# A change to a kernel

A Trainium2 kernel in Tile. Each change is traced through the code before it is run; then its result is given, and at the end why.

## The inputs

From the reference program:

~~~python
D_MODEL = 1024
BATCH = 1
SEQ = 256
DEPTH = 1
CTX_LEN = 256
GRID_W = 64
EPS = 1e-6
N_MOD = 9
D_FF = 2816
M_HEADS = 4
M_HD = 128
M_W = M_HEADS * M_HD
CONV_W = 3
CHUNK = 128
POOL_WINDOWS = (2, 4, 8, 16)
POOL_GROUPS = len(POOL_WINDOWS)
POOL_W = 512
POOL_GW = POOL_W // POOL_GROUPS
MIX_W = M_W + POOL_W
M_COLS = 3 * M_W + 4 * M_HEADS
IN_COLS = M_COLS + POOL_W
DEPTH_2 = 2
CHUNK_2 = 64
Q_BLOCK = 128
N_BRANCHES = 3
BRANCH_WIDTH = 512
SB_HEADS = 8
SB_HEAD_DIM = BRANCH_WIDTH // SB_HEADS
CONV_CHANNELS = BRANCH_WIDTH
CONV_WIDTH = 31
GLA_HEADS = 4
GLA_KEY_DIM = BRANCH_WIDTH // 2
GLA_VALUE_DIM = BRANCH_WIDTH
GLA_HEAD_K = GLA_KEY_DIM // GLA_HEADS
GLA_HEAD_V = GLA_VALUE_DIM // GLA_HEADS
GLA_GATE_RANK = 16
GLA_GATE_TAU = 16.0
NORM_EPS = 1e-6
IN_WIDTHS = (
    BRANCH_WIDTH, BRANCH_WIDTH, BRANCH_WIDTH,
    2 * CONV_CHANNELS,
    GLA_KEY_DIM, GLA_KEY_DIM, GLA_VALUE_DIM,
    GLA_VALUE_DIM,
    GLA_GATE_RANK,
    N_BRANCHES * D_MODEL,
)
def setup_inputs(seed=0):
    out = dict(first_inputs(seed))
    for name, value in second_inputs(seed + 1).items():
        if name != "x":
            out[name + "_2"] = value
    return out
def setup_inputs(seed=0):
    import zlib
    import numpy as np
    out = dict(_drawn_inputs(seed))
    spreads = {}
    factors = {'conv_b': 3.141,
     'i_bias': 6.059,
     'head_norm': 2.898,
     'conv_ln_b_2': 5.466,
     'gla_b_alpha_2': 8.0}
    for name, (base, spread) in spreads.items():
        noise = np.random.default_rng([zlib.crc32(name.encode()), seed]).standard_normal(out[name].shape)
        drawn = base * np.exp(spread * noise) if base else spread * noise
        out[name] = __import__('jax').numpy.asarray(drawn.astype(out[name].dtype))
    for name, factor in factors.items():
        out[name] = (out[name] * factor).astype(out[name].dtype)
    return out
~~~

## The kernel

This version passes the check below. Parts that the changes do not touch are left out, as marked.

~~~python
# ... lines 1 to 5 stand in the diff
F32 = mybir.dt.float32
F32R = mybir.dt.float32r
AF = mybir.ActivationFunctionType
ALU = mybir.AluOpType
PSUM = bass.MemoryType.PSUM
P = 128
D = 1024
KD = 8
NF = 22
HD = 512
NEG = -1.0e30
PIECE = 1024
NA = 16
C_ID, C_TRI, C_NEG, C_GT, C_MEAN, C_IND, C_END = 0, 128, 256, 384, 512, 640, 642
class Builder:
    def __init__(self, ctx, tc, nc, a):
        self.ctx, self.tc, self.nc, self.a = ctx, tc, nc, a
        self.cst = ctx.enter_context(tc.tile_pool(name="cst", bufs=1))
        self.b2 = None
        self.last_norm = None
        self.pair = []
# ... lines 27 to 36 stand in the diff
        t = (pool or self.cst).tile(shape, F32, name="l_" + name)
        self.nc.sync.dma_start(out=t, in_=self.a[name] if src is None else src)
        return t
    def bank(self, tag="s"):
        return self.pp.tile([P, HD], F32, tag=tag, name="ps" + tag)
    def pieces(self, ctx, n):
        self.wh = ctx.enter_context(self.tc.tile_pool(name="wh", bufs=n, side="right", reuse_waits="tile"))
    def chunk(self, src, n, w):
        raw = self.wp.tile([P, PIECE], F32, tag="raw", name="raw")
        r = raw[:, :n * w].rearrange("p (a b) -> p a b", b=w)
        self.last_dma = self.nc.sync.dma_start(out=r, in_=src)
        return r
# ... lines 49 to 52 left out
    def split(self, src, n, w, pool=None, slots=None):
        out = []
        m = PIECE // w
        for j0 in range(0, n, m):
            nr = min(m, n - j0)
            raw = self.chunk(src[:, j0:j0 + nr], nr, w)
            if slots:
                hi, lo = slots.pop(0)
            else:
                hi, lo = [(pool or self.wh).tile([P, PIECE], F32R, tag=q, name=q) for q in ("hi", "lo")]
            h, l = [q[:, :nr * w].rearrange("p (a b) -> p a b", b=w) for q in (hi, lo)]
            self.hilo(h, l, raw)
            out += [(h[:, i], l[:, i]) for i in range(nr)]
        return out
    def mm3(self, out, st, mv, first, last):
        mm = self.nc.tensor.matmul
        mm(out=out, lhsT=st[0], rhs=mv[0], start=first, stop=False)
        mm(out=out, lhsT=st[0], rhs=mv[1], start=False, stop=False)
# ... lines 71 to 77 stand in the diff
        nc.vector.tensor_scalar(out=m[:, :width], in0=ss, scalar1=c / n, scalar2=c * 1e-6,
                                op0=ALU.mult, op1=ALU.add)
        r = self.sm.tile([P, 4], F32, tag="rs", name="rs")
        nc.gpsimd.tensor_tensor(out=r[:, :width], in0=m[:, :width], in1=self.mhalf[:, :width],
                                op=ALU.pow)
        return r[:, :width]
    def sq(self, src, acc, scale=1.0):
        j = self.sm.tile([P, HD], F32, tag="junk", bufs=1, name="junk")
        self.nc.scalar.activation(out=j[:, :src.shape[-1]], in_=src, func=AF.Square, scale=scale, accum_out=acc)
    def sq_half(self, src, ss, hf, c=1.0):
        self.sq(src, ss[:, hf:hf + 1], 1.0 / (32.0 * c))
        if hf == 0:
            self.nc.vector.tensor_scalar(out=ss[:, 0:1], in0=ss[:, 0:1], scalar1=1e-6 / (c * c), scalar2=None, op0=ALU.add)
    def rstd2(self, ss):
        m = self.sm.tile([P, 4], F32, tag="ms", name="ms")[:, 0:1]
        self.nc.vector.tensor_tensor(out=m, in0=ss[:, 0:1], in1=ss[:, 1:2], op=ALU.add)
# ... lines 94 to 96 left out
    def transposes(self, ps, src, n):
        for i in range(n):
            b = slice(i * P, i * P + P)
            self.nc.tensor.transpose(ps[:, b], src[:, b], self.ident)
# ... lines 101 to 103 left out
    def stats(self, z, hf, ss, grow, c):
        self.sq_half(z, ss, hf, c)
        if self.b2:
            y = self.b2.tile([P, HD], F32, tag="yz", bufs=4, name="yz")
        elif hf == 0:
            if not self.pair:
                t = self.md.tile([P, D], F32, tag="mraw", bufs=2, name="yz")
                self.pair = [t[:, HD:], t[:, :HD]]
            y = self.pair.pop()
        else:
            y = self.sm.tile([P, HD], F32, tag="y", bufs=3, name="yz")
        self.nc.vector.tensor_tensor(out=y, in0=z, in1=grow[:, hf * HD:hf * HD + HD], op=ALU.mult)
        return y
    def residual(self, y, ss, x, norm=True, gpre=None):
# ... lines 118 to 120 left out
        hs = (slice(0, HD), slice(HD, D))
        for hf, s in enumerate(hs):
            nc.vector.scalar_tensor_tensor(out=x[:, s], in0=y[hf], scalar=r, in1=x[:, s],
                                           op0=ALU.mult, op1=ALU.add)
# ... lines 125 to 129 left out
        if self.b2 is None:
            y = [self.mp.tile([P, HD], F32, tag="xs", bufs=2, name="xs") for _ in hs]
        for hf, s in enumerate(hs):
# ... lines 133 to 145 left out
    def pre_g(self, y, h, t):
        for hf in range(2):
# ... lines 148 to 150 left out
            ks = slice(4 * hf, 4 * hf + 4)
            ts = slice(t * P, t * P + P)
            self.hilo(h[0][:, ks, ts], h[1][:, ks, ts], v)
    def pre_mod(self, xs, A, S, i, h, t):
        for hf in range(2):
            ps = self.bank()
            self.transposes(ps, xs[hf], 4)
            v = ps.rearrange("p (k t) -> p k t", t=P)
            ks = slice(4 * hf, 4 * hf + 4)
            ts = slice(t * P, t * P + P)
            tmp = self.sm.tile([P, 4, P], F32, tag="y", bufs=3, name="tmp")
            for q in range(4):
                k = 4 * hf + q
                self.affine(hf, tmp[:, q], v[:, q], A, S, k, i)
            self.hilo(h[0][:, ks, ts], h[1][:, ks, ts], tmp)
    def affine(self, on_dve, out, src, A, S, k, i):
        nc = self.nc
        sc, sh = A[:, k, i:i + 1], S[:, k, i:i + 1]
        if on_dve:
            nc.vector.tensor_scalar(out=out, in0=src, scalar1=sc, scalar2=sh, op0=ALU.mult, op1=ALU.add)
        else:
# ... lines 172 to 177 stand in the diff
            tmp = self.sm.tile([P, HD], F32, tag="y", bufs=3, name="tmp")
            for i in (1, 0):
                c = slice(256 * (1 - i), 256 * (2 - i))
                self.affine(k % 2, tmp[:, c], ps[:, c], A, S, k, i)
            self.hilo(h[0][:, k], h[1][:, k], tmp)
    def ffn_a(self, pool, wa, h, T, side=iter(()), rate=1, late=None, wx=None):
        fs = range(2 if late else 4 if wx else 0, NF)
        def room():
            out = []
            for tag, n in ([("ga", NA), ("gb", NF - NA)] if T > 256 else [("g", NF)]):
                hi, lo = [pool.tile([P, n, T], F32R, tag=tag + q, name=tag + q) for q in ("_hi", "_lo")]
                out += [(hi[:, f], lo[:, f]) for f in range(n)]
            return out, hi, lo
        if wx:
            g, ghi, glo = room()
            w = []
            for gu, p in enumerate((None, wx)):
                with (self.tc.issue_after(self.first_norm.ins) if gu else ExitStack()):
                    w.append([x for c in range(2) for x in
                              self.split(wa[2 * gu + c].rearrange("p (k j) n -> p k (j n)", j=4), 4, HD, p)])
            for t in range(2):
                ts = slice(t * P, t * P + P)
                ps = [self.bank("g") for _ in range(2)]
                for gu in range(2):
                    for k in range(KD):
                        if gu and k == 4:
                            self.flush()
                        self.mm3(ps[gu], [h[0][:, k, ts], h[1][:, k, ts]], w[gu][k], k == 0, k == KD - 1)
                gt = self.silu_mul(ps, HD)
                pt = self.bank()
                self.transposes(pt, gt, 4)
# ... lines 209 to 229 stand in the diff
            for gu in range(2):
                for k in range(KD):
                    self.mm3(ps[gu], w[KD * gu + k], [h[0][:, k], h[1][:, k]], k == 0, k == KD - 1)
                if rate > 1:
                    next(side, None)
            self.gated(ps, g[f], T)
            for _ in range(1 if rate == 1 else rate - 2):
                next(side, None)
        for _ in side:
            pass
        return g
    def silu_mul(self, ps, T):
        nc = self.nc
        sg = self.sm.tile([P, HD], F32, tag="y", bufs=3, name="y")
        nc.scalar.activation(out=sg[:, :T], in_=ps[0], func=AF.Silu)
        g = self.sm.tile([P, HD], F32, tag="y", bufs=3, name="g")
# ... lines 246 to 249 left out
    def down(self, wb, s, nf, NT, tail, grow, c, done, pool=None, slots=None):
# ... lines 251 to 253 left out
        while nt < len(steps) and sum(n for _, _, n in steps[-nt - 1:]) <= tail:
            nt += 1
        z = [[None, None] for _ in range(NT)]
        ss = [self.sm.tile([P, 2], F32, tag=f"ss{t}", name="ss") for t in range(NT)]
        def run(t, hf, f, n, w):
            if f == 0:
                z[t][hf] = self.bank("s" if NT == 4 and hf else "g")
            ts = slice(t * P, t * P + P)
            for q in range(n):
                self.mm3(z[t][hf], [v[:, ts] for v in s[f + q]], w[q], f + q == 0, f + q == nf - 1)
# ... lines 264 to 269 left out
        def get(hf, f, n, slots):
            return hf, f, n, self.split(wb[hf][:, f:f + n], n, HD, pool, slots)
        for st in steps[:len(steps) - nt]:
            w = get(*st, None)
            for t in range(NT):
                run(t, *w)
        if callable(slots):
            slots = slots()
        ws = [get(*st, slots) for st in steps[len(steps) - nt:]]
        for t in range(NT):
            for i, w in enumerate(ws):
# ... lines 281 to 307 stand in the diff
    def mod_sums(self, blk, accs):
        nc = self.nc
        for k in range(KD):
            c = self.md.tile([P, D], F32, tag="mraw", bufs=2, name="mraw")
            nc.sync.dma_start(out=c, in_=self.a["wmod"][blk // 3, :, k])
            for i, acc in enumerate(accs):
                sc = self.sT[:, k, i:i + 1]
                if k == 0:
                    nc.vector.tensor_scalar(out=acc, in0=c, scalar1=sc, scalar2=None, op0=ALU.mult)
# ... lines 317 to 333 stand in the diff
            if j:
                self.one_plus(dst[:, :, :n], g, slice(0, KD))
    def mod_rows(self, g, tiles):
        nc = self.nc
        yield from self.mod_sums(3 * g + 2, tiles)
        for hf in range(2):
            s = slice(hf * HD, hf * HD + HD)
            b = self.sm.tile([P, HD], F32, tag="y", bufs=3, name="brow")
            nc.sync.dma_start(out=b[0:1], in_=self.a["bgate"][g:g + 1, s])
            for t in tiles:
                nc.vector.tensor_tensor(out=t[0:1, s], in0=t[0:1, s], in1=b[0:1], op=ALU.add)
            pss = []
            for t in tiles:
                hi, lo = [self.sm.tile([P, HD], F32R, tag="y", bufs=3, name="row" + q) for q in "hl"]
                self.hilo(hi, lo, t[:, s])
                pss.append(self.bank())
                nc.tensor.matmul(out=pss[-1], lhsT=self.nones, rhs=hi, start=True, stop=False)
                nc.tensor.matmul(out=pss[-1], lhsT=self.nones, rhs=lo, start=False, stop=True)
            npo = self.sm.tile([P, HD], F32, tag="y", bufs=3, name="npo")
            nc.sync.dma_start(out=npo, in_=self.a["npost1"][g:g + 1, s].to_broadcast([P, HD]))
            for t, ps in zip(tiles, pss):
                nc.vector.scalar_tensor_tensor(out=t[:, s], in0=ps, scalar=-1.0, in1=npo, op0=ALU.mult, op1=ALU.mult)
            yield
    def block1(self):
        nc, tc, a = self.nc, self.tc, self.a
# ... lines 359 to 366 stand in the diff
        self.mp = st.enter_context(tc.tile_pool(name="mp", bufs=1))
        st2 = ExitStack()
# ... lines 369 to 374 stand in the diff
        stg = ExitStack()
        gp = stg.enter_context(tc.tile_pool(name="gp", bufs=1))
        self.md = stg.enter_context(tc.tile_pool(name="md", bufs=1))
        for q in ("_hi", "_lo"):
            gp.tile([P, NF - NA, 512], F32R, tag="gb" + q, name="first")
        xs = gp.tile([P, 4, D], F32, tag="ga_hi", name="xs")
        for t in range(4):
            s2 = self.sm.tile([P, 2], F32, tag="s2", name="s2")
# ... lines 383 to 392 stand in the diff
        with stg:
            def mods():
                with tc.issue_after(self.last_dma.ins):
                    self.scb = [self.bcast("gr0%d" % i, a["cc"][i:i + 1], self.mp) for i in range(2)]
                    for t in self.scb:
                        nc.scalar.activation(out=t, in_=t, func=AF.Silu)
                    g1 = self.mod_cols(1, 2)
                    for _ in range(2):
                        next(g1)
                        yield
                yield from g1
                yield from self.mod_cols(2, 1)
                rows.extend(self.mp.tile([P, D], F32, tag="gr0%d" % i, name="grow") for i in range(2))
                yield from self.mod_rows(0, rows[:2])
# ... lines 407 to 413 stand in the diff
                i = 0 if t >= 2 else 1
                xs = self.residual(z, ss, toks[t])
                self.pending.append(lambda: self.pre_mod(xs, A1, S1, i, h, t))
            def room():
                free.extend(self.slots(gp.tile([P, 8192], F32R, tag="ga_hi", name="wxh")) +
                            self.slots(gp.tile([P, 6144], F32R, tag="ga_lo", name="wxl")))
                return free
            free = []
            self.down(a["fb0"], g, NF, 4, 6, [grc0, grc0, grx0, grx0], 0.5, done, None, room)
            w = self.split(a["wi1"][0], KD, HD, None, free)
            vps = []
            for t in range(4):
# ... lines 426 to 428 left out
                for k in range(KD):
                    ts = slice(t * P, t * P + P)
                    self.mm3(vps[t], [h[0][:, k, ts], h[1][:, k, ts]], w[k], k == 0, k == KD - 1)
# ... lines 432 to 434 left out
        with tc.tile_pool(name="m1", bufs=1) as mp1, tc.tile_pool(name="m1r", bufs=2) as mr1:
            mix = self.mixer1(hp, mp1, mr1, h, vps)
        self.open_b2()
        def done(t, z, ss):
            xs = self.residual(z, ss, self.x[t])
            self.pending.append(lambda: self.pre_mod(xs, A2, S2, 0, h, t))
        h = self.new_h(self.b2, 256)
        with tc.tile_pool(name="wx1", bufs=1, reuse_waits="tile") as wx:
# ... lines 443 to 446 left out
        grx2 = self.b2.tile([P, D], F32, tag="grow", name="grow")
        with tc.tile_pool(name="md", bufs=2, reuse_waits="tile") as self.md:
# ... lines 449 to 451 left out
    def ffn(self, i, h, grow, nxt, side=iter(())):
        with ExitStack() as st:
            gp = st.enter_context(self.tc.tile_pool(name="g2", bufs=1, reuse_waits="tile"))
            wx = st.enter_context(self.tc.tile_pool(name="wx", bufs=6, reuse_waits="tile"))
            g = self.ffn_a(gp, self.a["fa%d" % i], h, 256, side, wx=wx)
            h = self.new_h(self.b2, 256) if nxt else None
            self.down(self.a["fb%d" % i], g, NF, 2, 10, [grow, grow], 0.5, self.chain2(nxt, grow, h), wx)
        return h
    def chain2(self, nxt, grow, h):
        gpre = None
        if nxt:
            gpre = self.bcast("gpre", self.a["npre2"][nxt[0], nxt[1]:nxt[1] + 1], self.b2)
        def done(t, z, ss):
            r = self.residual(z, ss, self.x[t], nxt is not None, gpre)
            if nxt:
# ... lines 467 to 470 left out
    def bcast(self, name, src, pool, n=D):
        t = pool.tile([P, n], F32, tag=name, name=name)
        self.nc.sync.dma_start(out=t, in_=src.to_broadcast([P, n]))
        return t
    def dump(self, name, tiles):
        if name in self.a:
            for t, s in enumerate(tiles):
                self.nc.sync.dma_start(out=self.a[name][t * P:(t + 1) * P], in_=s)
    def mixer1(self, hp, mp, mr, h, vps):
        nc, tc, a = self.nc, self.tc, self.a
        mm = nc.tensor.matmul
        LAT = slice(256, 512)
        ALL = slice(0, 512)
        hk = lambda k, s: [h[0][:, k, s], h[1][:, k, s]]
        cw = self.load("conv1_w", [P, 4, 3], mp)
        cb = self.load("conv1_b", [P, 4], mp)
        wq = mp.tile([P, 4, P], F32, tag="wq", name="wq")
        nc.sync.dma_start(out=wq, in_=a["wq1"])
        wk = self.load("wk1", [P, 4, P], mp)
        gb = self.load("gbias", [P, 1], mp)
        mk = self.load("masks1", [P, 2 * P], mp)
# ... lines 492 to 496 left out
        qT = self.mp.tile([P, D], F32, tag="cx0", name="qT").rearrange("p (h t) -> p h t", h=4)
        kT = self.mp.tile([P, D], F32, tag="cx1", name="kT").rearrange("p (h t) -> p h t", h=4)
        kn = mp.tile([P, 4, 4, P], F32, tag="kn", name="kn")
        og = self.mp.tile([P, D], F32, tag="gr00", name="og").rearrange("p (t e) -> p t e", t=2)
        up = mp.tile([P, 2, HD], F32, name="u_pool")
        hn = self.bcast("hn", a["hnorm"], mp, HD)
        psc = self.load("poolsc", [P, 4], mp)
        mix = [t[:, :, 0:256] for t in h]
        def natural(grp, toks, evac):
            w = self.split(a["wi1"][grp], KD, HD)
            for t in toks:
                ps = self.bank("g")
                for k in range(KD):
                    self.mm3(ps, hk(k, slice(t * P, t * P + P)), w[k], k == 0, k == KD - 1)
                evac(t, ps)
                yield
        def main():
            wg = self.split(a["wg1"], KD, P)
            for t in range(4):
                nc.scalar.copy(out=v1[:, t, :, 0:128], in_=vps[t].rearrange("p (h e) -> p h e", h=4))
                yield
            pg = self.bank("g")
            for k in range(KD):
                self.mm3(pg, wg[k], hk(k, ALL), k == 0, k == KD - 1)
            for q in range(2):
                b0 = 64 * q
                nc.vector.tensor_scalar(out=IF[0:32, q], in0=pg[b0:b0 + 32], scalar1=gb[b0:b0 + 32],
                                        scalar2=None, op0=ALU.add)
                nc.vector.tensor_scalar(
                    out=IF[32:64, q].rearrange("p (s t) -> p s t", s=2),
                    in0=pg[b0 + 32:b0 + 64].rearrange("p (s t) -> p s t", s=2)[:, :, ::-1],
                    scalar1=gb[b0 + 32:b0 + 64], scalar2=None, op0=ALU.add)
            yield
            for m in range(4):
                w = self.split(a["wi1u"][m // 2][:, 8 * (m % 2):8 * (m % 2) + 8], KD, P)
                ps = self.bank("g")
                for k in range(KD):
                    self.mm3(ps, w[k], hk(k, ALL), k == 0, k == KD - 1)
                conv_head(m, ps)
                yield
        def rest():
            yield from natural(2, (2, 3), lambda t, ps: nc.scalar.copy(out=up[:, t - 2], in_=ps))
            yield from pool()
            with tc.issue_after(lasts[-1].ins):
                yield from natural(1, (2, 3), lambda t, ps: nc.scalar.activation(
                    out=og[:, t - 2], in_=ps, func=AF.Tanh, scale=0.5))
        def conv_head(m, ps):
            u = mr.tile([P, 2, 258], F32, tag="A", name="upad")
            nc.gpsimd.memset(u[:, :, 0:1], 0.0)
            nc.gpsimd.memset(u[:, :, 257:258], 0.0)
            nc.scalar.copy(out=u[:, :, 1:257], in_=ps.rearrange("p (s t) -> p s t", s=2))
            acc = mr.tile([P, 2, 256], F32, tag="B", name="cacc")
            nc.vector.tensor_scalar(out=acc, in0=u[:, :, 0:256], scalar1=cw[:, m, 0:1],
                                    scalar2=cb[:, m:m + 1], op0=ALU.mult, op1=ALU.add)
            for j in (1, 2):
                nc.vector.scalar_tensor_tensor(out=acc, in0=u[:, :, j:j + 256], scalar=cw[:, m, j:j + 1],
                                               in1=acc, op0=ALU.mult, op1=ALU.add)
            u = mr.tile([P, 512], F32, tag="uT", bufs=1, name="uT")
            a2 = acc.rearrange("p s t -> p (s t)")
            with tc.issue_after(lasts[-1].ins):
                nc.scalar.activation(out=u, in_=a2, func=AF.Tanh, scale=0.5)
            nc.vector.scalar_tensor_tensor(out=u, in0=u, scalar=1.0, in1=a2, op0=ALU.add, op1=ALU.mult)
# ... lines 559 to 568 left out
        def mlstm():
# ... lines 570 to 577 left out
            nc.vector.scalar_tensor_tensor(out=t1, in0=Fg, scalar=0.0, in1=t0, op0=ALU.min, op1=ALU.subtract)
            b = mp.tile([64, 512], F32, name="bcum")
            nc.vector.tensor_tensor_scan(out=b, data0=rst[:, 0], data1=t1, initial=0.0,
                                         op0=ALU.mult, op1=ALU.add)
            e = t1
            nc.vector.tensor_tensor(out=e, in0=Ig, in1=b, op=ALU.subtract)
            M = t0.rearrange("p (c t) -> p c t", c=4)
            nc.vector.tensor_tensor_scan(out=t0, data0=rst[:, 1], data1=e, initial=NEG,
                                         op0=ALU.add, op1=ALU.max)
# ... lines 587 to 589 left out
            for c in range(4):
                nc.vector.tensor_scalar(out=M[:, c], in0=M[:, c], scalar1=m[:, c:c + 1], scalar2=None, op0=ALU.max)
                nc.vector.tensor_tensor(out=m[:, c + 1:c + 2], in0=b3[:, c, 127:128], in1=M[:, c, 127:128], op=ALU.add)
# ... lines 593 to 596 left out
            nc.vector.tensor_tensor(out=rs[:, 2:4].rearrange("p s (c t) -> p (s c) t", c=2),
                                    in0=e.rearrange("p (c t) -> p c t", c=4),
                                    in1=M[:, :, 127:128].to_broadcast([64, 4, P]), op=ALU.subtract)
            nc.vector.tensor_tensor(out=rs[:, 4].rearrange("p (c t) -> p c t", c=2),
                                    in0=m[:, 2:4, None].to_broadcast([64, 2, P]), in1=M[:, 2:4], op=ALU.subtract)
            nc.vector.scalar_tensor_tensor(out=rs[:, 5], in0=b[:, LAT], scalar=-1.0, in1=Mf[:, LAT],
                                           op0=ALU.mult, op1=ALU.subtract)
            ao = mp.tile([64, 4], F32, name="ao")
            nc.vector.tensor_tensor(out=ao, in0=m[:, 0:4], in1=M[:, :, 127], op=ALU.subtract)
# ... lines 606 to 613 left out
            nc.scalar.copy(out=rn[32:64], in_=rs[32:64, :, ::-1])
# ... lines 615 to 637 left out
            for hd in range(4):
# ... lines 639 to 658 left out
                pss = {}
# ... lines 660 to 713 left out
            for c in range(2):
# ... lines 715 to 721 left out
                hi, lo = mix[0][:, 4:8, cs], mix[1][:, 4:8, cs]
# ... lines 723 to 736 left out
                dT = mr.tile([P, 2, 258], F32, tag="A", name="dT")[:, 0, :256]
# ... lines 738 to 748 left out
    def block2(self, l, h, last):
# ... lines 750 to 753 left out
        with tc.tile_pool(name="m2", bufs=1) as mp, tc.tile_pool(name="m2r", bufs=2) as mr:
# ... lines 755 to 765 left out
    def mixer2(self, l, mp, mr, h):
# ... lines 767 to 774 left out
        wn, ws = a["w2n"][l], a["w2s"][l]
# ... lines 776 to 795 left out
        def natural(col, n, evac, tmajor=False):
            pv = [self.bank("g")[:, :n] for _ in range(2)]
            src = wn[:, KD * col:KD * (col + n)].rearrange("p (k n) -> p k n", n=n)
# ... lines 799 to 887 left out
        def stick():
# ... lines 889 to 891 left out
            def first(i, q):
                sp = mr.tile([P, 384], F32, tag="sp", name="sp")
                ex = mr.tile([P, 384], F32, tag="ex", bufs=3, name="ex")
# ... lines 895 to 901 left out
                nc.vector.scalar_tensor_tensor(out=sp, in0=ps[:, :384], scalar=0.0, in1=ex, op0=ALU.max, op1=ALU.add)
                return i, q, ps, sp, ex
            def second(i, q, ps, sp, ex):
                mm(out=ps[:, :384], lhsT=self.cc[:, C_TRI:C_TRI + P], rhs=sp, start=False, stop=False,
                   skip_group_check=True)
                mm(out=ps[:, P:256], lhsT=self.cc[:, C_NEG:C_NEG + P], rhs=sp[:, 256:384], start=False, stop=True,
# ... lines 908 to 913 left out
                for q in range(2):
                    hs = slice((2 * i + q) * 64, (2 * i + q) * 64 + 64)
# ... lines 916 to 930 left out
        def linear():
            Ss = [[mp.tile([P, 256], F32, tag=f"S{n}{p}", name="S") for p in range(2)] for n in range(2)]
# ... lines 933 to 936 left out
            for t in range(2):
# ... lines 938 to 942 left out
                nc.vector.tensor_tensor(out=la, in0=ps, in1=bal, op=ALU.add)
# ... lines 944 to 946 left out
                nc.vector.scalar_tensor_tensor(out=la, in0=la, scalar=0.0, in1=l1, op0=ALU.min, op1=ALU.subtract)
                lds.append((la, l2))
            yield
            for t, (la, l2) in enumerate(lds):
                ps = self.bank()
                mm(out=ps[:, :256], lhsT=self.cc[:, C_GT:C_GT + P], rhs=la, start=True, stop=True)
                for p in range(2):
                    mm(out=ps[:, 256 + 2 * p:258 + 2 * p], lhsT=la[:, p * P:p * P + P],
                       rhs=self.cc[:, C_IND:C_IND + 2], start=True, stop=True)
# ... lines 956 to 962 left out
            for t in range(2):
                po = self.bank()
                for n in range(2):
                    kd = mr.tile([P, 256], F32, tag="kd", name="kd")
                    nc.vector.scalar_tensor_tensor(out=kd, in0=gk[:, t], scalar=self.cc[:, C_IND + n:C_IND + n + 1],
                                                   in1=lds[t], op0=ALU.mult, op1=ALU.mult)
                    cur, old = Ss[n], Ss[1 - n]
                    for p in range(2):
# ... lines 971 to 973 left out
                        for q in range(2):
                            rr, cs = slice(64 * q, 64 * q + 64), slice(P * q, P * q + P)
                            nc.vector.scalar_tensor_tensor(out=cur[p][rr, cs], in0=old[p][rr, cs],
                                                           scalar=lams[t][rr, p, n:n + 1], in1=ps[rr, cs],
                                                           op0=ALU.mult, op1=ALU.add)
# ... lines 979 to 986 left out
                for hd in range(4):
                    hs = slice(hd * P, hd * P + P)
# ... lines 989 to 993 left out
        with ExitStack() as after:
            for ins in lasts.values():
                after.enter_context(tc.issue_after(ins.ins))
            for dh in range(2):
                gs = slice(4 * dh, 4 * dh + 4)
                nc.scalar.activation(out=gt[:, gs], in_=gt[:, gs], func=AF.Tanh, scale=0.5)
                if dh == 0:
# ... lines 1001 to 1008 left out
                    for t in range(2):
# ... lines 1010 to 1012 left out
                        ts = slice(t * P, t * P + P)
                        self.hilo(br[2][0][:, :, ts], br[2][1][:, :, ts], ps.rearrange("p (k t) -> p k t", t=P))
                    nc.scalar.activation(out=gt[:, 16:20], in_=gt[:, 16:20], func=AF.Tanh, scale=0.5)
                else:
                    for g in (1, 2):
                        gs = slice(8 * g + 4, 8 * g + 8)
                        nc.scalar.activation(out=gt[:, gs], in_=gt[:, gs], func=AF.Tanh, scale=0.5)
        mT = (mp.tile([P, KD, 256], F32R, tag="qz", name="mg_hi"), mp.tile([P, KD, 256], F32R, tag="gs", name="mg_lo"))
        for dh in range(2):
            acc = mp.tile([P, 4, 256], F32, tag="macc", name="macc")
            for g in range(3):
                w = self.split(a["wbr"][l, g, dh], 4, HD)
                for i in range(4):
                    k = 4 * dh + i
                    ms = slice(i * P, i * P + P)
                    ps = self.bank("g")[:, :256]
                    for q in range(4):
                        self.mm3(ps, [w[q][0][:, ms], w[q][1][:, ms]], [br[g][0][:, q], br[g][1][:, q]], q == 0, q == 3)
                    dst = acc[:, i]
                    if g:
                        dst = mr.tile([P, 256], F32, tag="mtmp", name="mtmp")
                    nc.vector.scalar_tensor_tensor(out=dst, in0=gt[:, 8 * g + k], scalar=1.0, in1=ps,
                                                   op0=ALU.add, op1=ALU.mult)
                    if g:
                        nc.vector.tensor_tensor(out=acc[:, i], in0=acc[:, i], in1=dst, op=ALU.add)
                    if g == 2:
                        nc.scalar.activation(out=mT[0][:, k], in_=acc[:, i], func=AF.Copy, scale=0.5)
                        nc.vector.scalar_tensor_tensor(out=mT[1][:, k], in0=acc[:, i], scalar=0.5,
                                                       in1=mT[0][:, k].bitcast(F32), op0=ALU.mult, op1=ALU.subtract)
        return mT
    def interleave(self, main, sides):
        live = list(sides)
        def step(i):
            for sd in list(live):
                st, gen, rate = sd
                if i is None or st <= i:
                    for _ in range(rate):
                        try:
                            next(gen)
# ... lines 1052 to 1054 left out
        for i, _ in enumerate(main):
# ... lines 1056 to 1058 left out
    def open_b2(self):
        self.b2 = self.ctx.enter_context(self.tc.tile_pool(name="b2", bufs=1, side="right", reuse_waits="tile"))
        self.rid = self.b2.tile([P, P], F32R, name="rid")
        self.nc.vector.tensor_copy(out=self.rid, in_=self.ident)
        self.rmask = self.b2.tile([P, 384], F32R, name="rmask")
        m2 = self.sm.tile([P, HD], F32, tag="y", bufs=3, name="m2")[:, :384]
        self.nc.sync.dma_start(out=m2, in_=self.a["masks2"])
        self.nc.vector.tensor_copy(out=self.rmask, in_=m2)
    def start2(self):
# ... lines 1068 to 1071 left out
        for t in range(2):
# ... lines 1073 to 1075 left out
                self.sq_half(self.x[t][:, hf * HD:hf * HD + HD], s2, hf)
            r = self.rstd2(s2)
            xg = [self.b2.tile([P, HD], F32, tag="yz", bufs=4, name="yz") for _ in range(2)]
            for hf in range(2):
                s = slice(hf * HD, hf * HD + HD)
                self.first_norm = self.nc.vector.scalar_tensor_tensor(out=xg[hf], in0=self.x[t][:, s], scalar=r, in1=gpre[:, s],
                                                    op0=ALU.mult, op1=ALU.mult)
            self.pre_g(xg, h, t)
# ... lines 1084 to 1089 stand in the diff
        self.nones = self.cst.tile([P, P], F32R, name="nones")
        nc.vector.tensor_copy(out=self.nones, in_=self.cc[:, C_NEG:C_NEG + P])
        self.eps = self.cst.tile([P, 1], F32, name="eps")
        nc.gpsimd.memset(self.eps, 1e-6)
# ... lines 1094 to 1103 stand in the diff
                h = b.block2(l, h, l == 1 or "b21" not in parts)
        if parts[-1] == "b1":
            b.dump("out", b.x)
def _pool_matrix():
    import numpy as np
    n, gw = 256, 64
    out = np.zeros((4, n, n), np.float64)
    for g, win in enumerate((2, 4, 8, 16)):
        def mean(m):
            lo, hi = win // 2, win - 1 - win // 2
            r = np.zeros((m, m))
            for t in range(m):
                s, e = max(t - lo, 0), min(t + hi, m - 1)
# ... lines 1117 to 1119 left out
    return np.ascontiguousarray(out.transpose(2, 0, 1).reshape(2, 128, 4, n).transpose(1, 0, 2, 3)).astype(np.float32)
def _consts():
    import numpy as np
    c = np.zeros((128, C_END), np.float32)
    i = np.arange(128)
    r, q = i[:, None], i[None, :]
    c[:, C_ID:C_ID + 128] = np.eye(128)
    c[:, C_TRI:C_TRI + 128] = -1.0 * (r >= q)
    c[:, C_NEG:C_NEG + 128] = -1.0
# ... lines 1129 to 1133 left out
    m1 = np.concatenate([np.where(r <= q, 0.0, NEG), np.where(r >= q, 0.0, NEG)], 1)
    m2 = np.concatenate([m, np.zeros((128, 128)), m], 1)
    return c, m1.astype(np.float32), m2.astype(np.float32)
def _resets():
    import numpy as np
# ... lines 1139 to 1141 left out
def pack(d):
    import numpy as np
    d = {k: np.asarray(v) for k, v in d.items()}
    f = np.float32
    o = {"poolA": _pool_matrix(), "resets": _resets()}
    o["cst"], o["masks1"], o["masks2"] = _consts()
    o["x"], o["ctx"] = d["x"][0], d["ctx"][0]
    ct = np.zeros((128, 8, 32), f)
    ct[:, :, 0] = d["c"][0].reshape(8, 128).T
    ct[:, :, 1] = d["c_ctx"].reshape(8, 128).T
    o["cT"] = ct
# ... lines 1153 to 1159 stand in the diff
    o["bcol"] = bb[:, :2].reshape(6, 8, 128).transpose(2, 0, 1)
    o["bgate"], o["npost1"] = bb[:, 2], d["norm_post"][0]
    o["npre1"] = d["norm_pre"][0].reshape(3, 8, 128).transpose(2, 0, 1)
    def gate_up(wg, wu):
        w = np.stack([wg, wu], 0).reshape(2, 8, 128, NF, 128)
        return w.transpose(3, 2, 0, 1, 4).reshape(NF, 128, 16, 128)
    def downp(w):
        n = w.shape[0] // 128
        return w.reshape(n, 128, 2, 512).transpose(2, 1, 0, 3)
    fi, fo = d["ffn_w_in"][0], d["ffn_w_out"][0]
    for i in range(2):
# ... lines 1171 to 1177 stand in the diff
            n = "ffn%d_" % (i + 1)
            o["fa%d" % j] = gate_up(d[n + "w_gate_2"][l], d[n + "w_up_2"][l])
            o["fb%d" % j] = downp(d[n + "w_down_2"][l])
    for i in range(1, 6):
        v = o["fa%d" % i] = o["fa%d" % i].copy()
        w = v[:4].reshape(4, 128, 2, 2, 4, 128).transpose(2, 3, 1, 4, 0, 5)
        v[:4] = w.reshape(4, 128, 16, 128)
    w = d["w_in"][0]
    def actp(w):
        return w.reshape(8, 128, -1).transpose(1, 0, 2)
# ... lines 1188 to 1197 left out
    o["conv1_w"] = d["conv_w"][0].reshape(3, 4, 128).transpose(2, 1, 0)
    o["conv1_b"] = d["conv_b"][0].reshape(4, 128).T
# ... lines 1200 to 1202 left out
    o["poolsc"] = d["pool_scale"][0].reshape(4, 128).T
    o["hnorm"] = d["head_norm"][0][None]
    w2 = d["w_in_2"]
    def tiles(w):
        n = w.shape[1] // 128
        return w.reshape(8, 128, n // 2, 2, 128).transpose(2, 1, 3, 0, 4).reshape(n // 2, 128, 16, 128)
    nat, stat = [], []
    for l in range(2):
        v = w2[l]
        kl = np.concatenate([v[:, 2816:3072], v[:, 4096:4112]], 1)
        nat.append(np.concatenate([actp(q).reshape(128, -1)
# ... lines 1214 to 1218 left out
    o["conv2_w"] = d["conv_w_2"].reshape(2, 31, 4, 128).transpose(0, 3, 2, 1)
    o["conv2_v"] = np.stack([d[n].reshape(2, 4, 128).transpose(0, 2, 1)
# ... lines 1221 to 1223 left out
    o["wbr"] = d["w_branch_2"].reshape(2, 3, 4, 128, 2, 512).transpose(0, 1, 4, 3, 2, 5)
    o["w_out2"] = np.stack([downp(d["w_out_2"][l]) for l in range(2)], 0)
    return {k: np.ascontiguousarray(v) for k, v in o.items()}
def kernel(**inputs):
    import concourse.bacc as _bacc
    from concourse.bass_utils import run_bass_kernel_spmd as _run
# ... lines 1230 to 1235 left out
    a["out"] = nc.dram_tensor("out_0_dram", (256, D), F32, kind="ExternalOutput").ap()
# ... lines 1237 to 1239 left out
    return r.results[0]["out_0_dram"].reshape(1, 256, D)
~~~

## The check

Each version is built for the chip and then run in the instruction-level simulator with its race detector on. The run must end, and the outputs must be finite and agree with the reference within bounds. A version can fail by a data race, a semaphore race, a deadlock, NaN or inf, wrong values, a read of memory that it has not written, or a refusal by the build. The simulator fills memory that was never written with NaN and refuses most reads of bytes that still belong to an earlier tile. Tile gives a tile its slot at its first write; tiles of one tag take their slots in the order in which the code first writes them, while other ready work may be reordered; a deadlock over slots is found when the kernel is built. The race detector takes semaphore waits and drains, with what follows from them, as order. Queue order serves between TensorE's matmuls and transposes, except in the row-tile case below; on another engine it does not order a compute instruction's write after an earlier compute instruction's read, whatever the distance. It also counts as data races, when nothing orders them, two engines on one PSUM bank and 32-partition quadrant, reads included; two matmuls from different row tiles of one tiling mode into one bank and quadrant; and two Pool instructions in which different Q7 cores both read or both write the same 16 partitions, the cores being counted from each operand's start partition. A wait on an engine's compute instruction covers its earlier compute instructions. Most reads of SBUF or PSUM bytes last written under another tensor's name are refused, padding included.

## Change 1, to the kernel above

~~~diff
--- before.py
+++ after.py
@@ -1,5 +1,5 @@
 from contextlib import ExitStack
-from itertools import chain
+from itertools import chain, islice
 import concourse.bass as bass
 import concourse.tile as tile
 from concourse import mybir
@@ -27,10 +27,8 @@
         self.pending = []
         self.sm = ctx.enter_context(tc.tile_pool(name="sm", bufs=2))
         self.pp = ctx.enter_context(tc.tile_pool(name="pp", bufs=4, space=PSUM))
-        self.cc = self.load("cst", [P, C_END])
         self.mhalf = self.cst.tile([P, 4], F32, name="mhalf")
         nc.gpsimd.memset(self.mhalf, -0.5)
-        self.ident = self.cc[:, C_ID:C_ID + P]
         self.x = [self.cst.tile([P, D], F32, name=f"x{t}") for t in range(2)]
         self.wp = ctx.enter_context(tc.tile_pool(name="wp", bufs=4, side="right", reuse_waits="tile"))
     def load(self, name, shape, pool=None, src=None):
@@ -71,7 +69,7 @@
         mm(out=out, lhsT=st[1], rhs=mv[0], start=False, stop=last)
     def hilo(self, hi, lo, src):
         self.nc.scalar.copy(out=hi, in_=src)
-        self.nc.vector.tensor_tensor(out=lo, in0=src, in1=hi.bitcast(F32), op=ALU.subtract)
+        self.last_hilo = self.nc.vector.tensor_tensor(out=lo, in0=src, in1=hi.bitcast(F32), op=ALU.subtract)
     def rstd(self, ss, n, width, c=1.0):
         nc = self.nc
         m = self.sm.tile([P, 4], F32, tag="ms", name="ms")
@@ -172,6 +170,7 @@
             nc.scalar.activation(out=out, in_=src, func=AF.Identity, scale=sc, bias=sh)
     def pre_mod_all(self, xs, A, S, h, ks):
         for k in ks:
+            yield
             ps = self.bank()
             for t in range(4):
                 self.nc.tensor.transpose(ps[:, t * P:t * P + P], xs[t][:, k * P:k * P + P], self.ident)
@@ -209,21 +208,20 @@
                 self.hilo(ghi[:, 0:4, ts], glo[:, 0:4, ts], pt.rearrange("p (f t) -> p f t", f=4))
         if late:
             pss = [[self.bank("g")[:, :T] for _ in range(2)] for _ in range(2)]
-            for hf in range(2):
-                if hf:
+            for q in range(4):
+                w = self.split(wa[q // 2][:, 8 * (q % 2):8 * (q % 2) + 8], 8, P)
+                if q == 3:
+                    for _ in late:
+                        pass
                     g = room()[0]
-                ws = [self.split(wa[f][:, 8 * hf:8 * hf + 8], 8, P) for f in range(2)]
-                for f, w in enumerate(ws):
+                for f in range(2):
                     for gu in range(2):
-                        for q in range(4):
-                            k = 4 * hf + q
-                            self.mm3(pss[f][gu], w[4 * gu + q], [h[0][:, k], h[1][:, k]], k == 0, k == KD - 1)
-                            if q % 2:
-                                next(late, None)
-                    if hf:
+                        for k in (2 * q, 2 * q + 1):
+                            next(late, None)
+                            self.mm3(pss[f][gu], w[4 * f + 2 * gu + k % 2], [h[0][:, k], h[1][:, k]],
+                                     k == 0, k == KD - 1)
+                    if q == 3:
                         self.gated(pss[f], g[f], T)
-                for _ in late:
-                    pass
         for f in fs:
             ps = [self.bank("g")[:, :T] for _ in range(2)]
             w = self.split(wa[f], 16, P)
@@ -281,27 +279,29 @@
                 if i == len(ws) - 1:
                     self.flush()
                 run(t, *w)
-    def mod_first(self, hf):
+    def mod_first(self, q):
         nc = self.nc
         ps = self.bank()
-        for k in range(KD):
-            c = self.chunk(self.a["wmod0"][hf, :, 2 * k:2 * k + 2], 2, HD)
-            for j in range(2):
-                nc.tensor.matmul(out=ps[32 * j:32 * j + 32], lhsT=self.sT[:, k], rhs=c[:, j],
-                                 start=k == 0, stop=k == KD - 1)
-            yield
-        R = self.mp.tile([64, HD], F32, tag="modR", name="modR")
-        nc.scalar.copy(out=R, in_=ps[:64])
+        for k in range(0, KD, 2):
+            c = self.chunk(self.a["wmod0"][q, :, 2 * k:2 * k + 4], 4, 256)
+            for i in range(4):
+                j = i % 2
+                nc.tensor.matmul(out=ps[32 * j:32 * j + 32, :256], lhsT=self.sT[:, k + i // 2], rhs=c[:, i],
+                                 start=k + i // 2 == 0, stop=k + i // 2 == KD - 1)
+            yield
+        R = self.mp.tile([64, 256], F32, tag="modR", name="modR")
+        nc.scalar.copy(out=R, in_=ps[:64, :256])
         ps = self.bank()
-        for q in range(4):
-            nc.tensor.transpose(ps[:, 64 * q:64 * q + 64], R[:, P * q:P * q + P], self.ident[:64, :64])
-        v = ps[:, :256].rearrange("p (q j r) -> p q j r", q=4, j=2)[:, :, :, 0:2]
+        for i in range(2):
+            nc.tensor.transpose(ps[:, 64 * i:64 * i + 64], R[:, P * i:P * i + P], self.ident[:64, :64])
+        v = ps[:, :128].rearrange("p (q j r) -> p q j r", q=2, j=2)[:, :, :, 0:2]
         A, S = self.AS[0]
-        ks = slice(4 * hf, 4 * hf + 4)
+        ks = slice(2 * q, 2 * q + 2)
         for dst, j in ((S, 0), (A, 1)):
             nc.vector.tensor_tensor(out=dst[:, ks], in0=v[:, :, j], op=ALU.add,
-                                    in1=self.bcol[:, j, ks, None].to_broadcast([P, 4, 2]))
+                                    in1=self.bcol[:, j, ks, None].to_broadcast([P, 2, 2]))
         self.one_plus(A[:, ks], 0, ks)
+        yield
     def one_plus(self, A, j, ks):
         self.nc.vector.scalar_tensor_tensor(
             out=A, in0=A, scalar=1.0, in1=self.npre1[:, j, ks, None].to_broadcast(A.shape), op0=ALU.add, op1=ALU.mult)
@@ -317,17 +317,19 @@
                 else:
                     nc.vector.scalar_tensor_tensor(out=acc, in0=c, scalar=sc, in1=acc, op0=ALU.mult, op1=ALU.add)
             yield
+    def mod_tile(self, src, dst, k, n):
+        w = self.md.tile([P, D], F32, tag="mraw", bufs=2, name="mraw")
+        self.nc.sync.dma_start(out=w, in_=src)
+        for i in range(n):
+            out = w if i == n - 1 else self.mp.tile([P, D], F32, tag="gr10", name="junk")
+            self.nc.vector.scalar_tensor_tensor(out=out, in0=w, scalar=1.0, in1=self.scb[i], op0=ALU.mult,
+                                                op1=ALU.mult, accum_out=dst[:, k, i:i + 1])
     def mod_cols(self, g, n):
         nc = self.nc
         for j in range(2):
             dst = self.AS[g][1 - j]
             for k in range(KD):
-                w = self.md.tile([P, D], F32, tag="mraw", bufs=2, name="mraw")
-                nc.sync.dma_start(out=w, in_=self.a["wmodT"][2 * g - 2 + j, k])
-                for i in range(n):
-                    out = w if i == n - 1 else self.mp.tile([P, D], F32, tag="gr10", name="junk")
-                    nc.vector.scalar_tensor_tensor(out=out, in0=w, scalar=1.0, in1=self.scb[i], op0=ALU.mult,
-                                                   op1=ALU.mult, accum_out=dst[:, k, i:i + 1])
+                self.mod_tile(self.a["wmodT"][2 * g - 2 + j, k], dst, k, n)
                 yield
             nc.vector.tensor_tensor(out=dst[:, :, :n], in1=self.bcol[:, 2 * g + j, :, None].to_broadcast([P, KD, n]),
                                     in0=dst[:, :, :n], op=ALU.add)
@@ -359,8 +361,6 @@
         st = ExitStack()
         whs = ExitStack()
         self.pieces(whs, 2)
-        self.npre1 = self.load("npre1", [P, 3, KD])
-        self.bcol = self.load("bcol", [P, 6, KD])
         self.sT = self.load("cT", [P, KD, 32])
         self.AS = [[self.cst.tile([P, KD, 2], F32, name=f"mod{q}{g}") for q in "as"] for g in range(3)]
         nc.scalar.activation(out=self.sT, in_=self.sT, func=AF.Silu)
@@ -369,6 +369,12 @@
         hp = st2.enter_context(tc.tile_pool(name="hp", bufs=1))
         cx = [self.mp.tile([P, D], F32, tag=f"cx{t}", name=f"cx{t}") for t in range(2)]
         toks = cx + self.x
+        m0, m1, m2, m3 = [self.mod_first(q) for q in range(4)]
+        for _ in islice(m0, 4):
+            pass
+        self.consts()
+        self.npre1 = self.load("npre1", [P, 3, KD])
+        self.bcol = self.load("bcol", [P, 6, KD])
         for t in range(4):
             nc.sync.dma_start(out=toks[t], in_=(a["ctx"] if t < 2 else a["x"])[(t % 2) * P:(t % 2 + 1) * P])
         h = self.new_h(hp, 512)
@@ -383,10 +389,10 @@
             for hf in range(2):
                 self.sq_half(toks[t][:, hf * HD:hf * HD + HD], s2, hf)
             nc.vector.tensor_scalar(out=xs[:, t], in0=toks[t], scalar1=self.rstd2(s2), scalar2=None, op0=ALU.mult)
-        def start(hf):
-            yield from self.mod_first(hf)
-            self.pre_mod_all([xs[:, t] for t in range(4)], *self.AS[0], h, range(4 * hf, 4 * hf + 4))
-        for _ in start(0):
+        def quarter(q):
+            return self.pre_mod_all([xs[:, t] for t in range(4)], *self.AS[0], h, (2 * q, 2 * q + 1))
+        late = chain(m1, quarter(1), m2, quarter(2), m3, quarter(3))
+        for _ in chain(m0, islice(m1, 1), quarter(0)):
             pass
         A1, S1 = self.AS[1]
         A2, S2 = self.AS[2]
@@ -407,7 +413,7 @@
                 rows.append(self.mp.tile([P, D], F32, tag="gr10", name="grow"))
                 yield from self.mod_rows(1, rows[2:])
             rows = []
-            g = self.ffn_a(gp, a["fa0"], h, 512, mods(), 3, start(1))
+            g = self.ffn_a(gp, a["fa0"], h, 512, mods(), 3, late)
             grx0, grc0, grx1 = rows
             h = self.new_h(hp, 512)
             def done(t, z, ss):
@@ -1084,6 +1090,8 @@
         return h
     def consts(self):
         nc = self.nc
+        self.cc = self.load("cst", [P, C_END])
+        self.ident = self.cc[:, C_ID:C_ID + P]
         self.rowsel = self.cst.tile([64, 8], F32, name="rowsel")
         nc.vector.tensor_copy(out=self.rowsel.rearrange("p (d r) -> p d r", d=2),
                               in_=self.ident[:64, :64].rearrange("p (d r) -> p d r", d=2)[:, :, 0:4])
@@ -1094,10 +1102,10 @@
 def build(tc, nc, a, parts=("b1", "b20", "b21")):
     with ExitStack() as ctx:
         b = Builder(ctx, tc, nc, a)
-        b.consts()
         if "b1" in parts:
             h = b.block1()
         else:
+            b.consts()
             h = b.start2()
         for l in range(2):
             if "b2%d" % l in parts:
@@ -1153,7 +1161,7 @@
     W, B = d["w_mod"][0], d["b_mod"][0]
     o["cc"] = np.stack([d["c"][0], d["c_ctx"]], 0)
     wb = W.reshape(1024, 9, 1024)
-    o["wmod0"] = W[:, :2048].reshape(8, 128, 2, 2, 512).transpose(3, 1, 0, 2, 4).reshape(2, 128, 16, 512)
+    o["wmod0"] = W[:, :2048].reshape(8, 128, 2, 4, 256).transpose(3, 1, 0, 2, 4).reshape(4, 128, 16, 256)
     o["wmod"] = wb[:, 2::3].reshape(8, 128, 3, 1024).transpose(2, 1, 0, 3)
     o["wmodT"] = wb[:, [3, 4, 6, 7]].transpose(1, 2, 0).reshape(4, 8, 128, 1024)
     bb = B.reshape(3, 3, 1024)
@@ -1171,7 +1179,8 @@
         o["fa%d" % i] = gate_up(fi[i][:, :2816], fi[i][:, 2816:])
         o["fb%d" % i] = downp(fo[i])
     v = o["fa0"] = o["fa0"].copy()
-    v[:2] = v[:2].reshape(2, 128, 2, 2, 4, 128).transpose(0, 1, 3, 2, 4, 5).reshape(2, 128, 16, 128)
+    u = v[:2].reshape(2, 128, 2, 4, 2, 128).transpose(3, 1, 0, 2, 4, 5).reshape(2, 2, 128, 8, 128)
+    v[:2] = u.transpose(0, 2, 1, 3, 4).reshape(2, 128, 16, 128)
     for l in range(2):
         for i in range(2):
             j = 2 + 2 * l + i
~~~

### Trace

1. The hunks in order:
- Import: adds `islice`.
- `__init__`: the `cst` load and `self.ident` leave.
- `hilo`: also stores `self.last_hilo`.
- `pre_mod_all`: gains a `yield` before each k and becomes a generator.
- `ffn_a` late branch: four passes q with one 8-piece `split` each. It touches four "g" banks, `wh` slots and `wa[0:2]`.
- `mod_first(q)`: quarters 256 columns wide. It touches one "s" bank for sums, one for transposes, `modR` [64,256] and A/S columns 2q, 2q+1.
- `mod_tile`: factored out of `mod_cols`.
- `block1`: `consts`, `npre1` and `bcol` come after four steps of the first quarter. The chain `late` replaces `start(1)`.
- `consts`: now loads `cst`. `build`: calls it only when b1 is absent.
- `pack`: new layouts for `wmod0` and the first two entries of `fa0`.

2. Who reads `self.cc`, `self.ident`, `self.nones` or `self.eps` before `consts()` in `block1`? The printed lines before it open pools, load `cT`, make AS, apply Silu to `sT`, make `cx` and run `islice(m0, 4)`. `mod_first` yields after k=0, 2, 4 and 6, so four nexts stop at the fourth yield, before `R`. Those steps use only `self.sT`, chunks and a bank. `self.ident[:64, :64]`, `self.bcol` and `self.npre1` are read on the fifth next, inside `chain(m0, ...)`, after all three loads. In the other branch `build` calls `b.consts()` before `start2`. `mhalf` stays in `__init__`. Nothing reads early.

3. `wmod0` layout. `W[:, :2048].reshape(8,128,2,4,256)` has axes k, p, j, quarter, n. `transpose(3,1,0,2,4)` gives quarter, p, k, j, n, and the reshape makes row 2k+j. With k=0 the chunk takes rows 0..3: i=0,1 are k=0 with j=0,1, and i=2,3 are k=1. The matmul uses `self.sT[:, k + i // 2]` and j = i % 2, which matches. At k=6, rows 12..15 are k=6 and 7, inside 16. The chunk is 4*256 = 1024 elements, exactly `PIECE`.

4. PSUM groups in `mod_first`. Does the second `start` clear the first group? j=0 writes partitions 0..31 and j=1 writes 32..63. The Trainium skill's PSUM page says that `first_mm` clears the bank over only the quadrants written, so the groups are independent. Start holds at `k + i // 2 == 0` once per j, and stop at 7 once per j. Both use all 128 contraction rows, hence one row tile. `R` reads `ps[:64, :256]`, all of it written.

5. Transposed view. i=0,1 write `ps[:, 0:64]` and `ps[:, 64:128]`. The view of `ps[:, :128]` has q=2, j=2, r=32, cut to r 0:2. `v[:, :, j]` is [128,2,2], as are `dst[:, ks]` with ks=2q..2q+1 and the broadcast `bcol`. Column 256q+128i belongs to k=2q+i, so the values land at the right k. VectorE takes one PSUM and one SBUF input. Both transposes contract from partition 0 of `R`, the same row tile. `modR` is made four times in one buffer; each copy follows the previous quarter's transposes in the code, so Tile can order the reuse.

6. Does the partial use of `m1` lose or repeat work? `islice(m1, 1)` performs one next and then ends without closing `m1`. `late` holds the same object and resumes at k=2. `m0` is exhausted before it, so quarter 0's A/S are written before `quarter(0)` reads them. `quarter(0)` then handles k=0 and 1 and is also drained.

7. Schedule in `ffn_a`: eight nexts per q, each before its `mm3`. In q=0, N1..N3 do m1 at k=2,4,6. N4 writes quarter 1's A/S and meets the final yield. N5 ends m1 and reaches quarter(1)'s first yield. N6 writes h[2]; N7 writes h[3] and starts m2; N8 does m2 at k=2. So q=0 reads h[0],h[1] from step 6, and q=1 reads h[2],h[3] after N9.

8. Middle pass: N9 and N10 finish m2's matmuls, N11 writes A/S for quarter 2, N12 is quarter(2)'s first yield, N13 writes h[4], N14 writes h[5] and starts m3, and N15, N16 do m3 at k=2,4. q=2 reads h[4],h[5] afterwards. N17 does k=6, N18 A/S, N19 the first yield, N20 h[6], N21 h[7]. Yet q=3 first runs `for _ in late: pass`, before N25, so the chain is already empty. `next(late, None)` then returns None. Every h read follows its write in the code, from which Tile derives waits.

9. Accumulation and weights. Each `pss[f][gu]` has its own "g" bank; k runs 0,1 then 2,3 up to 7, with start only at 0 and last only at 7. Four "g" banks are held, and `late` uses only "s", so the two tags' eight banks do not mix. `fa0` is viewed as f, p, gu, q, k2, n, then transposed to q, p, f, gu, k2, n. Row within a half is 4f+2gu+k2; the block is `wa[q//2]`, rows 8*(q%2) onward. The index `w[4 * f + 2 * gu + k % 2]` agrees for q=0, q=1 (second half of `wa[0]`) and q=3.

10. Can the slots lock? Tag "s" holds the m1 sum across quarter(0)'s banks, whose readers come immediately; at most the sum and passing banks live, against 4. In m0's case `consts` takes no bank. Tag `raw` has 4: m0's four chunks are freed by matmuls that need only `sT`, loaded before. `wh` has 2 pairs: q=2 takes the slot of q=0, whose matmuls precede it, and nothing in `late` takes `wh`. No waiter depends on a later write.

11. Does `room()` take xs's slot too soon? `xs` lives in `ga_hi`. Its last readers are quarter(3)'s transposes of k=7. At q=3 `late` is drained, then `room()` makes g tiles, first written by `gated` later. The release can be met. The bound arguments `xs[:, t]` and `h` were taken when `quarter` was called, before `h` is replaced.

12. Remaining places. `mod_tile` has the old body with the same tag `gr10` and the same `accum_out`. `last_hilo` is only an attribute. `mods` reads `self.last_dma` at its first next, in the f=2 loop after a `split`, so it is set. `cst` gets the same tiles, only later, and `modR` shrinks from 2 KiB to 1 KiB, so no sum is needed. The printed calls of `pre_mod_all` are all in `quarter`, and each generator is iterated.

13. Weighing: the riskiest new access is the read of h[2q], h[2q+1] in pass q against the generator that writes them. Quarter 1 finishes at N7 before N9, quarter 2 at N14 before N17, and quarter 3 by the drain `for _ in late`. No fault was found in layout, banks, slots or names. The forecast is that the version passes, with a small remainder for the left-out lines of `gated` and `new_h`.

Verdict before the run: it passes the check (chance of passing: 90 in 100).

### Result

The version passed the check.

## Why change 1 passed

A near version read memory that it had not written, or went out of bounds:

~~~text
RuntimeError: Attempt to read data for sbuf tensor h_hi_132 (id: 28) accessed memory that's uninitialized
~~~

From that version to this one (the hunks that bear on the fault; 4 others are left out):

~~~diff
--- before.py
+++ after.py
@@ -330,31 +325,4 @@
             self.nc.vector.scalar_tensor_tensor(out=out, in0=w, scalar=1.0, in1=self.scb[i], op0=ALU.mult,
                                                 op1=ALU.mult, accum_out=dst[:, k, i:i + 1])
-    def mod_first_dve(self, q):
-        nc = self.nc
-        t = self.mp.tile([P, D], F32, tag="gr10", name="acc")
-        acc = (t[:, :HD], t[:, HD:])
-        for k in range(0, KD, 2):
-            c = self.chunk(self.a["wmod0"][q, :, 2 * k:2 * k + 4], 4, 256)
-            for n in range(2):
-                v = c[:, 2 * n:2 * n + 2].rearrange("p a b -> p (a b)")
-                for i in range(2):
-                    sc = self.sT[:, k + n, i:i + 1]
-                    if k + n == 0:
-                        nc.vector.tensor_scalar(out=acc[i], in0=v, scalar1=sc, scalar2=None, op0=ALU.mult)
-                    else:
-                        nc.vector.scalar_tensor_tensor(out=acc[i], in0=v, scalar=sc, in1=acc[i], op0=ALU.mult, op1=ALU.add)
-                yield
-        ps = self.bank()
-        for b in range(4):
-            for i in range(2):
-                nc.tensor.matmul(out=ps[:, 2 * b + i:2 * b + i + 1], lhsT=acc[i][:, b * P:b * P + P],
-                                 rhs=self.cc[:, C_NEG:C_NEG + 1], start=True, stop=True)
-        v = ps[:, :8].rearrange("p (j q r) -> p j q r", j=2, q=2)
-        A, S = self.AS[0]
-        ks = slice(2 * q, 2 * q + 2)
-        for dst, j in ((S, 0), (A, 1)):
-            nc.vector.tensor_tensor(out=dst[:, ks], in0=self.bcol[:, j, ks, None].to_broadcast([P, 2, 2]),
-                                    in1=v[:, j], op=ALU.subtract)
-        self.one_plus(A[:, ks], 0, ks)
     def mod_cols(self, g, n):
         nc = self.nc
@@ -424,13 +392,5 @@
         def quarter(q):
             return self.pre_mod_all([xs[:, t] for t in range(4)], *self.AS[0], h, (2 * q, 2 * q + 1))
-        def late():
-            yield from m1
-            m2, m3 = self.mod_first_dve(2), self.mod_first(3)
-            yield from islice(m2, 2)
-            yield from quarter(1)
-            yield from m2
-            yield from m3
-            yield from quarter(2)
-            yield from quarter(3)
+        late = chain(m1, quarter(1), m2, quarter(2), m3, quarter(3))
         for _ in chain(m0, islice(m1, 1), quarter(0)):
             pass
~~~

In pass q, `self.mm3(...)` reads `h[..][:, 2q]` and `h[..][:, 2q + 1]`. For pass 0 `quarter(0)` writes them before `ffn_a` is called; for passes 1 to 3 only the generator `late` writes them. Eight nexts run per pass, so each quarter must finish in time. In `late = chain(m1, quarter(1), m2, quarter(2), m3, quarter(3))`, k=2 and 3 are written by next 7, k=4 and 5 by next 14, and k=6 and 7 by next 21. The first reads follow next 9, next 17 and, for pass 3, the drain `for _ in late`.

The near version had `yield from m3` before `yield from quarter(2)`, and an `m2` from `mod_first_dve` with eight yields. Counted by hand, `m3` begins at next 15 and has reached only its third yield at next 17, when pass 2 reads k=4; k=4 would be written at next 21. A read of k=4 before its write fits "sbuf tensor h_hi_132 ... uninitialized". The message names no column, so k=4 is likely.

The deciding rule is in the code: the generator must be advanced past the write before the read is emitted. The message shows that the simulator refuses such a read of unwritten bytes. The order of the chain keeps this version right.

The trace in hindsight. The forecast was right. Steps 7 and 8 decided it by counting the nexts, and the recount gives the same writes: h[2] at N6, h[3] at N7, h[4] at N13, h[5] at N14, h[6] at N20, h[7] at N21. Step 13 named this access as the riskiest, and the near version's message confirms that the danger was real.



The pass also settles the remainder that step 13 left for the unprinted lines of `gated` and `new_h`, as far as the simulator's check goes; nothing here was run on a chip.

To carry over. When a generator that writes tile slices is advanced between the matmuls that read them, number every `next` and every `yield`, and check that each slice's write falls before its first read in each pass, above all when the chained parts are reordered or their yield counts change.
